# A change to a kernel

A Trainium2 kernel in Tile for eight cores. Each change is traced through the code before it is run; then its result is given, and at the end why.

## The inputs

From the reference program:

~~~python
D_MODEL = 1024
BATCH = 1
SEQ = 512
DEPTH = 1
CHUNK = 64
EPS = 1e-6
GMLP_BLOCK = 128
GMLP_GROUPS = 4
GMLP_GROUP_DIM = 128
GMLP_WIDTH = GMLP_GROUPS * GMLP_GROUP_DIM
HG_HEADS = 8
HG_DK = 128
HG_DV = D_MODEL // HG_HEADS
HG_WIDTH = HG_HEADS * HG_DK
HG_VWIDTH = HG_HEADS * HG_DV
N_BRANCH = 2
D_FF = 4 * D_MODEL
IN_SPLITS = (GMLP_WIDTH, GMLP_WIDTH, HG_WIDTH, HG_WIDTH, HG_VWIDTH, HG_VWIDTH, D_MODEL, D_MODEL)
IN_COLS = sum(IN_SPLITS)
DEPTH_2 = 2
N_A = DEPTH_2 // 2
N_B = DEPTH_2 - N_A
N_HEADS = 16
HEAD_DIM = D_MODEL // N_HEADS
CONV_W = 3
D_FF_2 = 2816
Q_BLOCK = 128
_drawn_inputs = setup_float32
def setup_float32(seed=0):
    out = dict(first_inputs(seed))
    for name, value in second_inputs(seed + 1).items():
        if name != "x":
            out[name + "_2"] = value
    return out
def setup_float32(seed=0):
    import zlib
    import numpy as np
    out = dict(_drawn_inputs(seed))
    spreads = {}
    factors = {'gmlp_ln_g': 3.265,
     'gmlp_ln_b': 8.0,
     'gmlp_bs': 2.757,
     'hg_norm_g': 2.942,
     'attn_norm_2': 3.383,
     'ffn_norm_2': 5.384,
     'kv_norm_2': 28.985,
     'k_norm_2': 31.997,
     'q_norm_2': 27.439}
    for name, (base, spread) in spreads.items():
        noise = np.random.default_rng([zlib.crc32(name.encode()), seed]).standard_normal(out[name].shape)
        drawn = base * np.exp(spread * noise) if base else spread * noise
        out[name] = __import__('jax').numpy.asarray(drawn.astype(out[name].dtype))
    for name, factor in factors.items():
        out[name] = (out[name] * factor).astype(out[name].dtype)
    return out
def setup_inputs():
    return {k: jnp.asarray(v).astype(jnp.bfloat16) for k, v in setup_float32(0).items()}
~~~

## The kernel

This version passes the check below. Parts that the changes do not touch are left out, as marked.

~~~python
import concourse.bass as bass
from concourse import mybir
F32 = mybir.dt.float32
F16 = mybir.dt.float16
BF = mybir.dt.bfloat16
ACT = mybir.ActivationFunctionType
OP = mybir.AluOpType
AX = mybir.AxisListType
RG = [list(range(8))]
ALL8 = ("core_a", "core_b", "hbm")
EPS = 1e-6
def input_shard_spec():
    return {
        "gmlp_ln_g": (None, ALL8),
        "gmlp_ln_b": (None, ALL8),
        "gmlp_ws": (None, ("core_a", "core_b"), None, None),
        "gmlp_bs": (None, ("core_a", "core_b"), None),
        "w_up_a": (None, None, ALL8),
        "w_up_b": (None, None, ALL8),
        "w_out": (None, None, ALL8),
        "norm_ffn": (None, ALL8),
        "w_ff1": (None, None, ALL8),
# ... lines 23 to 33 left out
SEGS = ((0, 256), (256, 256))
# ... lines 35 to 38 left out
class Seg:
    def __init__(self, i, t0, W, prev):
        self.i, self.t0, self.W, self.prev = i, t0, W, prev
        self.NT, self.NC = W // 128, W // 32
        self.tiles = range(t0 // 128, (t0 + W) // 128)
class Kern:
    def __init__(self, tc, ins, out, es):
        self.tc, self.nc, self.ins, self.out, self.es = tc, tc.nc, ins, out, es
        self.uid = 0
        op = lambda n, **k: es.enter_context(tc.tile_pool(name=n, bufs=1, **k))
        self.cp, self.wp, self.agp, self.rot = op("const"), op("weights"), op("ag"), op("rot")
        self.pp = op("ps", space=bass.MemoryType.PSUM)
    def id(self):
        self.uid += 1
        return self.uid
    def a(self, s, shape, dt, name):
        return self.ap_.tile(shape, dt, name="%s_%d" % (name, s.i))
    def xt(self, s):
        return self.rot.tile([128, s.W], F32, name="xres_%d" % self.id(), tag="xres", bufs=5)
    def r(self, shape, dt, tag="t"):
        n = 1
        for d in shape[1:]:
            n *= d
        by = n * mybir.dt.size(dt)
        cls, bufs = ("w2k", 8) if by > 1024 else ("w1k", 16) if by > 512 else ("w5h", 8) if by > 64 else ("tiny", 24)
        return self.rot.tile(shape, dt, name="%s_%d" % (tag, self.id()), tag=cls, bufs=bufs)
    def ps(self, shape, dt=F32):
        return self.pp.tile(list(shape), dt, name="ps_%d" % self.id(), tag="ps", bufs=8)
    def mm(self, out, lhsT, rhs, start, stop):
        return self.nc.tensor.matmul(out, lhsT, rhs, start=start, stop=stop)
    def kmm(self, out, wfn, rfn, n):
        for j in range(n):
            self.mm(out, wfn(j), rfn(j), j == 0, j == n - 1)
    def act(self, out, in_, f, **kw):
        return self.nc.scalar.activation(out, in_, f, **kw)
    def tt(self, out, a, b, op, eng=None):
        return (eng or self.nc.vector).tensor_tensor(out, a, b, op)
    def stt(self, out, in0, s, in1, op0, op1):
        return self.nc.vector.scalar_tensor_tensor(out, in0, s, in1, op0, op1)
    def ts(self, out, in0, s1, op0, s2=None, op1=OP.bypass, eng=None):
        return (eng or self.nc.vector).tensor_scalar(out, in0, s1, s2, op0, op1)
    def agt(self, shape, dt, tag):
        return self.agp.tile(shape, dt, name="%s_%d" % (tag, self.id()), tag=tag, bufs={"ag": 5}.get(tag, 2))
    def gather(self, s, srcs, stream):
        outs = [self.agt([src.shape[0], 8] + list(src.shape[1:]), dt, tag) for src, dt, tag in srcs]
        with self.tc.collective(replica_groups=RG, shared_outs=[o[:] for o in outs], sems=len(srcs), stream="%s%d" % (stream, s.i)) as cc:
            incs = [cc.remote_dma_broadcast_einops(o[:], src, remote_sem=sem, repeat="R p f -> S p R f")
                    for o, (src, _, _), sem in zip(outs, srcs, cc.sems)]
            for o, inc, sem in zip(outs, incs, cc.sems):
                cc.wait_inc(sem, inc, acquire=[o[:]])
        return outs
    def a2a(self, s, src, F, dt, tag):
        o = self.agt([128, 8, F], dt, tag)
        with self.tc.collective(replica_groups=RG, shared_outs=[o[:]], sems=1, stream="m%d" % s.i) as cc:
            (recv,) = cc.sems
            inc = cc.remote_dma_broadcast_einops(o[:], src, remote_sem=recv, rearrange="R p S f -> S p R f")
            cc.wait_inc(recv, inc, acquire=[o[:]])
        return o
    def load(self, src, shape, name, pool=None):
        t = (pool or self.wp).tile(shape, BF, name=name)
        self.nc.sync.dma_start(t[:], src)
        return t
    def consts(self):
        nc, cp = self.nc, self.cp
        self.idf = cp.tile([128, 128], F32, name="idf")
        nc.gpsimd.memset(self.idf[:], 0.0)
        nc.gpsimd.affine_select(out=self.idf[:], in_=self.idf[:], compare_op=OP.not_equal, fill=1.0, base=0,
                                pattern=[[-1, 128]], channel_multiplier=1)
        self.nhalf = cp.tile([128, 8], F32, name="nhalf")
        nc.gpsimd.memset(self.nhalf[:], -0.5)
        self.epsc = cp.tile([128, 1], F32, name="epsc")
        nc.vector.memset(self.epsc[:], EPS)
        self.idb = cp.tile([128, 128], BF, name="idb")
        nc.vector.tensor_copy(self.idb[:], self.idf[:])
        self.idh = cp.tile([128, 128], F16, name="idh")
        nc.vector.tensor_copy(self.idh[:], self.idf[:])
        self.onesf = cp.tile([128, 128], F32, name="onesf")
        nc.vector.memset(self.onesf[:], 1.0)
        self.onesb = cp.tile([128, 128], BF, name="onesb")
        nc.vector.memset(self.onesb[:], 1.0)
        self.onerow = cp.tile([128, 256], F32, name="onerow")
        nc.vector.memset(self.onerow[:], 1.0)
    def consts2(self):
        nc, cp = self.nc, self.cp
        self.tri = cp.tile([128, 32], F32, name="tri")
        self.mq = cp.tile([128, 4], F32, name="mq")
        nc.gpsimd.memset(self.tri[:], 1.0)
        nc.gpsimd.memset(self.mq[:], 0.0)
        for r in range(4):
            s = slice(32 * r, 32 * r + 32)
            nc.gpsimd.affine_select(out=self.tri[s, :], in_=self.tri[s, :], compare_op=OP.is_ge, fill=0.0, base=0,
                                    pattern=[[1, 32]], channel_multiplier=-1)
            nc.gpsimd.memset(self.mq[s, r:r + 1], 1.0)
        self.cmask = cp.tile([128, 128], BF, name="cmask")
        nc.gpsimd.memset(self.cmask[:], 0.0)
        nc.gpsimd.affine_select(out=self.cmask[:], in_=self.cmask[:], compare_op=OP.is_ge, fill=-1e30, base=0,
                                pattern=[[-1, 128]], channel_multiplier=1)
        self.blk = cp.tile([128, 128], BF, name="blk")
        nc.vector.memset(self.blk[:], 0.0)
        nc.vector.memset(self.blk[0:64, 0:64], 1.0)
        nc.vector.memset(self.blk[64:128, 64:128], 1.0)
        self.sel = cp.tile([2, 2, 128], F32, name="sel")
        nc.gpsimd.tensor_copy(self.sel[:], self.idf[0:2, 0:2].unsqueeze(2).to_broadcast([2, 2, 128]))
    def loads(self):
        nc, ins = self.nc, self.ins
        b1 = self.ap_
        gm8 = self.cp.tile([8, 128], BF, name="gm8")
# ... lines 146 to 151 left out
        def win(base, n, name):
            return self.load(wi[0, :, bass.ds(pid * n + base, n)].rearrange("(j p) n -> p j n", p=128), [128, 8, n], name, b1)
# ... lines 154 to 163 left out
        self.g_mix = self.cp.tile([128, 8], F32, name="g_mix")
        nc.vector.tensor_copy(self.g_mix[:], p[:])
        vr = self.vr = self.cp.tile([64, 128], BF, name="vrow")
# ... lines 167 to 183 left out
        self.lnraw = b1.tile([128, 2, 64], BF, name="lnraw")
        nc.sync.dma_start(self.lnraw[:, 0, :], ins["gmlp_ln_g"][0:1, :].to_broadcast([128, 64]))
        nc.sync.dma_start(self.lnraw[:, 1, :], ins["gmlp_ln_b"][0:1, :].to_broadcast([128, 64]))
        self.bsrow = b1.tile([64, 128], BF, name="bsrow")
        nc.sync.dma_start(self.bsrow[:], ins["gmlp_bs"][0, 0:1, :].to_broadcast([64, 128]))
        ws = self.ws = self.load(ins["gmlp_ws"][0, 0], [128, 128], "ws", b1)
        self.xown = self.load(ins["x"][0, :, bass.ds(pid * 128, 128)].rearrange("(t p) c -> p t c", p=128), [128, 4, 128], "xown", b1)
        self.wupa = self.load(ins["w_up_a"][0].rearrange("(j p) n -> p j n", p=64), [64, 8, 128], "wupa", b1)
        self.wupb = self.std("w_up_b", 1024, 128, b1)
        self.wout = self.std("w_out", 1024, 128, b1)
        self.wff1 = self.std("w_ff1", 1024, 512)
        self.wff2 = self.std("w_ff2", 512, 1024)
        ai = ins["a_w_in_2"]
        self.wain = [self.load(ai[0, :, bass.ds(pid * 128 + 1024 * i, 128)].rearrange("(j p) n -> p j n", p=128), [128, 8, 128], "wain%d" % i) for i in range(3)]
        self.waout = self.std("a_w_out_2", 1024, 128)
        self.wup, self.wdn = [], []
        self.ffw(0)
    def loads1(self):
        nc, b1, vr, ws = self.nc, self.ap_, self.vr, self.ws
        p = self.ps((128, 64), BF)
        nc.tensor.transpose(p[:], vr[:], self.idb[0:64, 0:64])
        vc = self.cp.tile([128, 64], F32, name="vcol")
        nc.vector.tensor_copy(vc[:], p[:])
        c = lambda i, n=128: vc[0:n, i:i + 1]
        self.g_hg, self.g_ffn, self.g_fin = c(0), c(1), c(2)
        self.g_f = [c(4), c(5)]
        self.cv_a = [c(6 + i) for i in range(3)]
        self.cv_f = [[[c(9 + 6 * m + 3 * l + i) for i in range(3)] for m in range(3)] for l in range(2)]
        self.g_kv, self.g_q1 = vc[:, 27:35], vc[:, 35:43]
        self.bf_c, self.kn_c = c(43, 2), c(44)
        self.qn_c = self.cp.tile([128, 1], F32, name="qn_c")
        self.ts(self.qn_c[:], c(45), 0.125, OP.mult)
        self.gfa = self.cp.tile([128, 1], F32, name="gfa")
        self.tt(self.gfa[:], c(2), c(3), OP.mult)
        wtp = self.ps((128, 128), BF)
        nc.tensor.transpose(wtp[:], ws[:], self.idb[:])
        self.wsT = b1.tile([128, 128], BF, name="wsT")
        nc.vector.tensor_copy(self.wsT[:], wtp[:])
        nc.vector.memset(self.wsT[64:128, 0:64], 0.0)
    def std(self, n, K, cols, pool=None):
        return self.load(self.ins[n][0].rearrange("(j p) n -> p j n", p=128), [128, K // 128, cols], "w_" + n, pool)
    def ffw(self, l):
        nc, pid = self.nc, self.pid
        fu, fd = self.ins["ffn_w_up_2"], self.ins["ffn_w_down_2"]
        self.wup.append([self.load(fu[l, :, bass.ds(pid * 352 + 2816 * i, 352)].rearrange("(j p) n -> p j n", p=128), [128, 8, 352], "wup%d%d" % (l, i)) for i in range(2)])
        dn = self.wp.tile([128, 3, 1024], BF, name="wdn%d" % l)
        nc.sync.dma_start(dn[:, 0:2, :], fd[l, 0:256, :].rearrange("(j p) n -> p j n", p=128))
        nc.sync.dma_start(dn[0:96, 2, :], fd[l, 256:352, :])
        self.wdn.append(dn)
    def loads2(self):
        nc, ins, pid = self.nc, self.ins, self.pid
        kv, qg = ins["w_kvf_2"], ins["b_w_qg_2"]
        ld = lambda src, n, c: self.load(src[:, bass.ds(pid * 128 + c, 128)].rearrange("(j p) n -> p j n", p=128), [128, 8, 128], n)
        raw = {"k": ld(kv, "wk", 0), "v": ld(kv, "wv", 1024), "q": ld(qg[0], "wq", 0), "g": ld(qg[0], "wg", 1024)}
        wf = self.wp.tile([128, 8, 2], BF, name="wf")
        nc.sync.dma_start(wf[:], kv[:, bass.ds(pid * 2 + 2048, 2)].rearrange("(j p) n -> p j n", p=128), allow_slow_non_contiguous=True)
        raw["f"] = wf
        self.wbout = self.std("b_w_out_2", 1024, 128)
        self.ffw(1)
        self.raw = raw
    def fold(self):
        self.fw = {}
        for nm, g in (("k", self.g_kv), ("v", self.g_kv), ("q", self.g_q1), ("g", self.g_q1), ("f", self.g_kv)):
            w = self.raw[nm]
            n = w.shape[2]
            o = self.wp.tile([128, 8, n], F16, name="fold_" + nm)
            self.tt(o[:], w[:], g.unsqueeze(2).to_broadcast([128, 8, n]), OP.mult)
            self.fw[nm] = o
    def rstd(self, ss, n, w):
        t = self.r([128, w], F32, "rs_t")
        self.ts(t[:], ss, 1.0 / n, OP.mult, EPS, OP.add)
        r = self.r([128, w], F32, "rs_r")
        self.nc.gpsimd.tensor_tensor(r[:], t[:], self.nhalf[:, 0:w], OP.pow)
        return r
    def bcast(self, s, r4, dest=None):
        dg = self.r([128, s.NT, 128], F32, "diag")
        self.tt(dg[:], self.idf[:].unsqueeze(1).to_broadcast([128, s.NT, 128]), r4.unsqueeze(2).to_broadcast([128, s.NT, 128]), OP.mult)
        p = self.ps((128, s.W))
        self.mm(p[:], self.onesf[:], dg[:].rearrange("p a b -> p (a b)"), True, True)
        o = dest or self.r([128, s.W], F32, "rbc")
        self.act(o[:], p[:], ACT.Copy)
        return o
    def own_stats(self, s, srcs):
        n = len(srcs)
        p = self.ps((128, s.NT * n))
        for i, (src, sc) in enumerate(srcs):
            sq = self.r([128, s.W], BF, "sq")
            if sc is None:
                self.act(sq[:], src, ACT.Square)
            else:
                self.act(sq[:], src, ACT.Square, scale=sc)
            for t in range(s.NT):
                self.mm(p[:, s.NT * i + t:s.NT * i + t + 1], sq[:, 128 * t:128 * t + 128], self.onesb[:, 0:1], True, True)
        o = self.r([128, s.NT * n], F32, "st_own")
        self.nc.vector.tensor_copy(o[:], p[:])
        return o
    def send(self, s, x, g, more=()):
        h = self.r([128, s.W], F16, "hsend")
        if g is None:
            self.nc.vector.tensor_copy(h[:], x)
        else:
            self.ts(h[:], x, g, OP.mult)
        st = self.own_stats(s, [(x, None)] + [(x, m) for m in more])
        hg, sg = self.gather(s, [(h[:], F16, "ag"), (st[:], F32, "stag")], "m")
        n = st.shape[1]
        ss = self.r([128, n], F32, "st_sum")
        self.nc.vector.tensor_reduce(ss[:], sg[:].rearrange("p r t -> p t r"), axis=AX.X, op=OP.add)
        return hg, ss
    def rs(self, s):
        o = s.o
        p = self.ps((128, s.W))
        self.kmm(p[:], lambda j: self.idh[:], lambda j: o[:, j, :], 8)
        xn = self.xt(s)
        self.tt(xn[:], p[:], s.x[:], OP.add)
        return xn
    def b1_in(self, s):
        nc = self.nc
        ss = self.r([128, s.NT], F32, "ss1")
        for k, t in enumerate(s.tiles):
            junk = self.r([128, 1024], BF, "junk")
            if k % 2 == 0:
                self.act(junk[:], self.x4[t][:], ACT.Square, accum_out=ss[:, k:k + 1])
            else:
                nc.vector.tensor_tensor_reduce(junk[:], self.x4[t][:], self.x4[t][:], 1.0, 0.0, OP.mult, OP.add, ss[:, k:k + 1])
        r1 = self.rstd(ss[:], 1024, s.NT)
        dh = self.r([128, s.NT, 2, 128], BF, "dh")
        for k in range(s.NT):
            self.ts(dh[:, k, 0, :], self.idf[:], r1[:, k:k + 1], OP.mult)
            self.stt(dh[:, k, 1, :], self.idf[:], r1[:, k:k + 1], dh[:, k, 0, :], OP.mult, OP.subtract)
        hT = s.hT = self.a(s, [128, 8, s.W], F16, "hT")
        for j in range(8):
            p = self.ps((128, s.W))
# ... lines 316 to 320 left out
            else:
                self.ts(hT[:, j, :], p[:], self.g_mix[:, j:j + 1], OP.mult)
    def proj(self, s, w, m=128):
        o = self.ps((m, s.W))
        self.kmm(o[:], lambda j: w[:, j, :], lambda j: s.hT[:, j, :], 8)
        return o
    def tproj(self, s, w, n):
        o = self.ps((128, s.NT, n))
        for t in range(s.NT):
            for j in range(8):
                self.mm(o[:, t, :], s.hT[:, j, 128 * t:128 * t + 128], w[:, j, :], j == 0, j == 7)
        return o
    def b1_proj(self, s):
        nc, W, NT = self.nc, s.W, s.NT
# ... lines 335 to 338 left out
        zqc = self.a(s, [128, W], F32, "zqc")
        self.ts(zqc[:], zq[:], -40.0, OP.max)
        zi = self.tproj(s, self.wzi, 128)
        v = s.v = self.a(s, [128, NT, 128], F32, "v")
        self.act(v[:], zi[:], ACT.Copy)
        self.hg_pre(s, zfc, zqc)
        s.vbd = self.a(s, [128, NT, 4, 128], F32, "vbd")
        for t in range(NT):
            self.tt(s.vbd[:, t], v[:, t, :].unsqueeze(1).to_broadcast([128, 4, 128]), self.mq[:].unsqueeze(2).to_broadcast([128, 4, 128]), OP.mult, nc.gpsimd)
    def b1_zvu(self, s):
        W, NT = s.W, s.NT
        zv = self.tproj(s, self.wzv, 64)
        s.gv = self.a(s, [128, NT, 64], F32, "gv")
        self.act(s.gv[:], zv[:], ACT.Gelu)
        zu = self.proj(s, self.wzu, 64)
        s.u = self.a(s, [64, W], F32, "u")
        self.act(s.u[:], zu[:], ACT.Gelu)
    def b1_ga(self, s):
        ga = self.proj(s, self.wga)
        s.tga = self.a(s, [128, s.W], F32, "tga")
        self.act(s.tga[:], ga[:], ACT.Tanh, scale=0.5)
    def b1_gb(self, s):
        gb = self.proj(s, self.wgb)
        s.tgb = self.a(s, [128, s.W], F32, "tgb")
        self.act(s.tgb[:], gb[:], ACT.Tanh, scale=0.5)
    def b1_zo(self, s):
        zo = self.proj(s, self.wzo)
        s.zoc = self.a(s, [128, s.W], F32, "zoc")
        self.ts(s.zoc[:], zo[:], -40.0, OP.max)
    def b1_x(self, s):
        p = self.ps((128, s.W), BF)
        for k, t in enumerate(s.tiles):
# ... lines 371 to 373 left out
    def softplus_neg(self, s, z, name):
        e = self.r([128, s.W], F32, "spe")
        self.act(e[:], z, ACT.Exp, scale=-1.0)
        L = self.a(s, [128, s.W], F32, name)
        self.act(L[:], e[:], ACT.Ln, bias=1.0)
        return L
    def hg_pre(self, s, zfc, zqc):
        nc, W, NC = self.nc, s.W, s.NC
        L = self.softplus_neg(s, zfc[:], "Lf")
        C = s.C = self.a(s, [128, W], F32, "C")
# ... lines 384 to 411 left out
        s.dd = self.a(s, [128, NC], F32, "dd")
# ... lines 413 to 415 left out
    def hg_core(self, s):
        nc, W, NT, NC = self.nc, s.W, s.NT, s.NC
        kt, qt, v, dd = s.kt, s.qt, s.v, s.dd
        kTp = self.ps((128, W))
        for t in range(NT):
            nc.tensor.transpose(kTp[:, 128 * t:128 * t + 128], kt[:, 128 * t:128 * t + 128], self.idf[:])
        kT = self.a(s, [128, W], F32, "kT")
        self.act(kT[:], kTp[:], ACT.Copy)
        vbd = s.vbd
        T = s.T = self.a(s, [128, NC, 128], F32, "T")
        last = (lambda c: s.prev.T[:, s.prev.NC - 1, :] if c == 0 else T[:, c - 1, :])
        for t in range(NT):
            kvp = self.ps((128, 512))
            self.mm(kvp[:], kT[:, 128 * t:128 * t + 128], vbd[:, t].rearrange("p a b -> p (a b)"), True, True)
            for r in range(4):
                c = 4 * t + r
                if c == 0 and not s.prev:
                    nc.vector.tensor_copy(T[:, 0, :], kvp[:, 0:128])
                else:
                    self.stt(T[:, c, :], last(c), dd[:, c:c + 1], kvp[:, 128 * r:128 * r + 128], OP.mult, OP.add)
        A = self.ps((128, NT, 32))
        for c in range(NC):
            t, r = c // 4, c % 4
            self.mm(A[32 * r:32 * r + 32, t, :], kt[:, 32 * c:32 * c + 32], qt[:, 32 * c:32 * c + 32], True, True)
        Abd = self.a(s, [128, NT, 128], F32, "Abd")
        nc.gpsimd.memset(Abd[:], 0.0)
        for r in range(4):
            q = slice(32 * r, 32 * r + 32)
            self.tt(Abd[q, :, q], A[q, :, :], self.tri[q, :].unsqueeze(1).to_broadcast([32, NT, 32]), OP.mult)
        s.Abd, s.last = Abd, last
    def hg_out(self, s):
        nc, W, NT, NC = self.nc, s.W, s.NT, s.NC
        v, Abd, last = s.v, s.Abd, s.last
# ... lines 449 to 470 left out
        of = self.r([128, W], F16, "of")
        self.tt(of[:], og[:], eb[:], OP.mult)
        (s.oag,) = self.gather(s, [(of[:], F16, "ag")], "m")
    def gmlp(self, s):
        nc, W, NT, gv = self.nc, s.W, s.NT, s.gv
        st = self.r([128, 2, NT], F32, "lnst")
# ... lines 477 to 480 left out
        (s.stg,) = self.gather(s, [(st[:].rearrange("p a b -> p (a b)"), F32, "stag")], "g")
    def gmlp2(self, s):
        nc, W, NT, gv, stg = self.nc, s.W, s.NT, s.gv, s.stg
        ln = self.r([128, 2 * NT], F32, "lnsum")
# ... lines 485 to 508 left out
    def b1_up(self, s):
        W = s.W
# ... lines 511 to 520 left out
        (s.mag,) = self.gather(s, [(mix[:], F16, "ag")], "m")
    def b1_out(self, s):
        xo = self.ps((128, s.W))
        self.kmm(xo[:], lambda j: self.wout[:, j, :], lambda j: s.mag[:, j, :], 8)
# ... lines 525 to 527 left out
        s.h, s.ss = self.send(s, x1[:], self.g_ffn)
    def evac(self, i, out, in_):
        if i % 2:
            self.act(out, in_, ACT.Copy)
        else:
            self.nc.vector.tensor_copy(out, in_)
    def ff(self, s):
        W, h = s.W, s.h
        rb = self.bcast(s, self.rstd(s.ss[:], 1024, s.NT)[:])
        a = self.a(s, [128, 4, W], F16, "ffact")
        for m in range(4):
            p = self.ps((128, W))
            self.kmm(p[:], lambda j: self.wff1[:, j, 128 * m:128 * m + 128], lambda j: h[:, j, :], 8)
            z = self.r([128, W], F32, "ffz")
            self.stt(z[:], p[:], 0.0, rb[:], OP.max, OP.mult)
            self.act(a[:, m, :], z[:], ACT.Square)
        s.ffa = a
    def ff2(self, s):
        W, a = s.W, s.ffa
        parts = self.a(s, [128, 8, W], F16, "parts0")
        for d in range(8):
            p = self.ps((128, W))
            self.kmm(p[:], lambda j: self.wff2[:, j, 128 * d:128 * d + 128], lambda j: a[:, j, :], 4)
            self.evac(d, parts[:, d, :], p[:])
        s.o = self.a2a(s, parts[:], s.W, F16, "ag")
    def ff_rs(self, s):
        xp = s.xp = self.rs(s)
        s.h, s.ss = self.send(s, xp[:], self.gfa[:], more=[self.g_fin])
    def l0_in(self, s):
        nc, W, NT, h = self.nc, s.W, s.NT, s.h
        r1 = self.rstd(s.ss[:, 0:NT], 1024, NT)
        q = self.r([128, NT], F32, "q4")
        self.tt(q[:], r1[:], r1[:], OP.mult)
        q2 = self.r([128, NT], F32, "q42")
        self.tt(q2[:], q[:], s.ss[:, NT:2 * NT], OP.mult)
        r2 = self.rstd(q2[:], 1024, NT)
        rr4 = self.r([128, NT], F32, "rr4")
        self.tt(rr4[:], r1[:], r2[:], OP.mult)
        rr = self.bcast(s, rr4[:])
        r1b = self.bcast(s, r1[:])
        p = [self.ps((128, W)) for _ in range(3)]
        for i in (1, 2, 0):
            self.kmm(p[i][:], lambda j: self.wain[i][:, j, :], lambda j: h[:, j, :], 8)
        cs = self.r([128, W], F32, "cs")
        self.tt(cs[:], p[1][:], rr[:], OP.mult)
        ch0 = self.r([128, W], F32, "ch0")
        self.tt(ch0[:], p[2][:], cs[:], OP.mult)
        ch = s.ch = self.a(s, [128, 2 + W], F32, "ch")
        self.halo(s, ch[:, 0:2], s.prev and s.prev.ch[:, s.prev.W:s.prev.W + 2])
        self.tt(ch[:, 2:2 + W], ch0[:], rr[:], OP.mult)
        bs = self.r([128, W], F32, "bs_")
        self.tt(bs[:], p[0][:], rr[:], OP.mult)
        cvo = self.r([128, W], F32, "cvo")
        self.conv(s, ch, self.cv_a, cvo[:], 128)
        u = self.r([128, W], F16, "uu")
        self.tt(u[:], cvo[:], bs[:], OP.mult)
        x2 = self.xt(s)
        self.stt(x2[:], s.xp[:], self.g_fin, r1b[:], OP.mult, OP.mult)
        s.x = x2
        (s.uag,) = self.gather(s, [(u[:], F16, "ag")], "m")
    def halo(self, s, dst, src):
        if s.prev:
            self.nc.vector.tensor_copy(dst, src)
        else:
            self.nc.vector.memset(dst, 0.0)
    def conv(self, s, src, taps, out, n):
        W = s.W
        t0 = self.r([128, W], F32, "cv0")
        self.act(t0[0:n, :], src[0:n, 2:2 + W], ACT.Copy, scale=taps[2][0:n, :])
        t1 = self.r([128, W], F32, "cv1")
        self.stt(t1[0:n, :], src[0:n, 1:1 + W], taps[1][0:n, :], t0[0:n, :], OP.mult, OP.add)
        self.stt(out, src[0:n, 0:W], taps[0][0:n, :], t1[0:n, :], OP.mult, OP.add)
    def l0_out(self, s):
        xo = self.ps((128, s.W))
        self.kmm(xo[:], lambda j: self.waout[:, j, :], lambda j: s.uag[:, j, :], 8)
        xn = self.xt(s)
        self.tt(xn[:], xo[:], s.x[:], OP.add)
        s.x = xn
        s.h, s.ss = self.send(s, xn[:], self.g_f[0])
    def ffn(self, s, l):
        nc, W, h = self.nc, s.W, s.h
        rb = self.bcast(s, self.rstd(s.ss[:], 1024, s.NT)[:])
        g = self.a(s, [128, 3, W], F16, "ffg%d" % l)
        wa, wg = self.wup[l]
        am = self.a(s, [128, 3, 2 + W], F32, "am%d" % l)
        for m, n in ((slice(0, 2), 128), (2, 96)):
            self.halo(s, am[0:n, m, 0:2], s.prev and s.prev.am[0:n, m, s.prev.W:s.prev.W + 2])
        s.am = am
        for m in range(3):
            n = 128 if m < 2 else 96
            pa = self.ps((n, W))
            self.kmm(pa[:], lambda j: wa[:, j, 128 * m:128 * m + n], lambda j: h[:, j, :], 8)
            self.tt(am[0:n, m, 2:2 + W], pa[:], rb[0:n, :], OP.mult)
            cv = self.r([128, W], F32, "cvout")
            self.conv(s, am[:, m, :], self.cv_f[l][m], cv[0:n, :], n)
            si = self.r([128, W], F32, "si")
            self.act(si[0:n, :], cv[0:n, :], ACT.Silu)
            sr = self.r([128, W], F32, "sr")
            self.tt(sr[0:n, :], si[0:n, :], rb[0:n, :], OP.mult, nc.gpsimd)
            pg = self.ps((n, W))
            self.kmm(pg[:], lambda j: wg[:, j, 128 * m:128 * m + n], lambda j: h[:, j, :], 8)
            self.tt(g[0:n, m, :], pg[:], sr[0:n, :], OP.mult)
        s.g = g
    def down(self, s, l):
        W, g = s.W, s.g
        parts = self.a(s, [128, 8, W], F16, "parts%d" % (l + 1))
        dn = self.wdn[l]
        for d in range(8):
            p = self.ps((128, W))
            for m in range(3):
                n = 128 if m < 2 else 96
                self.mm(p[:], dn[0:n, m, 128 * d:128 * d + 128], g[0:n, m, :], m == 0, m == 2)
            self.evac(d, parts[:, d, :], p[:])
        s.o = self.a2a(s, parts[:], s.W, F16, "ag")
    def ffn_rs(self, s, l):
        s.x = self.rs(s)
        if l == 0:
            s.h, s.ss = self.send(s, s.x[:], None)
    def l1_tiles(self):
        A = self.ap_.tile
        self.nb = [A([128, 512], F32, name="nb%d" % h) for h in range(2)]
        self.kn = A([128, 512], F16, name="kn")
        self.vs = A([128, 4, 128], F16, name="vs")
    def l1_proj(self, s):
        nc, W, NT, h = self.nc, s.W, s.NT, s.h
        sl = slice(s.t0, s.t0 + W)
        r4 = self.rstd(s.ss[:], 1024, NT)
        rb = self.bcast(s, r4[:])
        def proj(nm, m=128):
            o = self.ps((m, W))
            self.kmm(o[:], lambda j: self.fw[nm][:, j, :], lambda j: h[:, j, :], 8)
            z = self.r([m, W], F32, "pj_" + nm)
            self.tt(z[:], o[:], rb[0:m, :], OP.mult)
            return z
        fz = proj("f", 2)
        fz2 = self.r([2, W], F32, "fz2")
        self.ts(fz2[:], fz[:], self.bf_c, OP.add, -40.0, OP.max)
        fe = self.r([2, W], F32, "fe")
        self.act(fe[:], fz2[:], ACT.Exp, scale=-1.0)
        fl = self.r([2, W], F32, "fl")
        self.act(fl[:], fe[:], ACT.Ln, bias=1.0)
        c = s.c = self.a(s, [2, W], F32, "cc")
        init = s.prev.c[:, s.prev.W - 1:s.prev.W] if s.prev else 0.0
        nc.vector.tensor_tensor_scan(c[:], self.onerow[0:2, 0:W], fl[:], init, OP.mult, OP.add)
        def hnorm(nm, gc, out):
            z = proj(nm)
            sq = self.r([128, W], BF, "sq")
            self.act(sq[:], z[:], ACT.Square)
            p = self.ps((128, W))
            self.mm(p[:], self.blk[:], sq[:], True, True)
            l = self.r([128, W], F32, "hn_l")
            self.act(l[:], p[:], ACT.Ln, scale=1.0 / 64, bias=self.epsc[:])
            e = self.r([128, W], F32, "hn_e")
            self.act(e[:], l[:], ACT.Exp, scale=-0.5)
            self.stt(out, z[:], gc, e[:], OP.mult, OP.mult)
        hnorm("k", self.kn_c, self.kn[:, sl])
        s.qn = self.a(s, [128, W], F16, "qn")
        hnorm("q", self.qn_c[:], s.qn[:])
        for hd in range(2):
            p = self.ps((128, W))
            self.mm(p[:], self.sel[:, hd, :], c[:], True, True)
            self.act(self.nb[hd][:, sl], p[:], ACT.Copy)
        vp = self.ps((128, NT, 128))
        for t in range(NT):
            for j in range(8):
                self.mm(vp[:, t, :], h[:, j, 128 * t:128 * t + 128], self.fw["v"][:, j, :], j == 0, j == 7)
        self.tt(self.vs[:, s.t0 // 128:s.t0 // 128 + NT, :], vp[:], r4[:].unsqueeze(2).to_broadcast([128, NT, 128]), OP.mult)
        gs = proj("g")
        s.tg = self.a(s, [128, W], F32, "tg")
        self.act(s.tg[:], gs[:], ACT.Tanh, scale=0.5)
    def l1_score(self, s):
        nc = self.nc
        s.P = []
        for k, i in enumerate(s.tiles):
            for hd in range(2):
                hs = slice(64 * hd, 64 * hd + 64)
                n = 128 * (i + 1)
                S = self.ps((128, n))
                self.mm(S[:], s.qn[hs, 128 * k:128 * k + 128], self.kn[hs, 0:n], True, False)
                self.mm(S[:, 128 * i:n], self.idb[:], self.cmask[:], False, True)
                sc = self.r([128, 512], F32, "sS")
                m = self.r([128, 1], F32, "sM")
                nc.vector.tensor_tensor_reduce(sc[:, 0:n], S[:], self.nb[hd][:, 0:n], 1.0, -3e38, OP.add, OP.max, m[:])
                nm = self.r([128, 1], F32, "sN")
                self.ts(nm[:], m[:], -1.0, OP.mult)
                P = self.r([128, 512], F16, "sP")
                rsum = self.r([128, 1], F32, "sR")
                self.act(P[:, 0:n], sc[:, 0:n], ACT.Exp, bias=nm[:], accum_out=rsum[:])
                s.P.append((P, rsum))
    def l1_att(self, s):
        nc = self.nc
        oT = self.r([128, s.W], F16, "oT")
        for k, i in enumerate(s.tiles):
            q = slice(128 * k, 128 * k + 128)
            ot = self.ps((128, 128))
            n = 128 * (i + 1)
            for hd in range(2):
                hs = slice(64 * hd, 64 * hd + 64)
                P, rsum = s.P[2 * k + hd]
                ri = self.r([128, 1], F32, "sI")
                nc.vector.reciprocal(ri[:], rsum[:])
                Pn = self.r([128, 512], F16, "sPn")
                self.ts(Pn[:, 0:n], P[:, 0:n], ri[:], OP.mult)
                tp = self.ps((128, n), F16)
                for j in range(i + 1):
                    nc.tensor.transpose(tp[:, 128 * j:128 * j + 128], Pn[:, 128 * j:128 * j + 128], self.idh[:])
                PT = self.r([128, 512], F16, "sPT")
                self.evac(hd, PT[:, 0:n], tp[:])
                for j in range(i + 1):
                    self.mm(ot[hs, :], self.vs[:, j, hs], PT[:, 128 * j:128 * j + 128], j == 0, j == i)
            self.stt(oT[:, q], s.tg[:, q], 1.0, ot[:], OP.add, OP.mult)
        (s.oag,) = self.gather(s, [(oT[:], F16, "ag")], "m")
    def l1_out(self, s):
        xo = self.ps((128, s.W))
        self.kmm(xo[:], lambda j: self.wbout[:, j, :], lambda j: s.oag[:, j, :], 8)
# ... lines 743 to 745 left out
        s.h, s.ss = self.send(s, xn[:], self.g_f[1])
    def finish(self, s):
        nc, W, NT = self.nc, s.W, s.NT
        xb = self.r([128, W], BF, "fin_b")
# ... lines 750 to 760 left out
    def build(self):
        segs = []
        for i, (t0, W) in enumerate(SEGS):
            segs.append(Seg(i, t0, W, segs[-1] if segs else None))
        def each(*fs):
            for f in fs:
                for s in segs:
                    f(s)
        with self.tc.manual_schedule():
            self.consts()
            with self.tc.tile_pool(name="b1", bufs=1, reuse_waits="tile") as self.ap_:
                self.loads()
                each(self.b1_in)
                self.consts2()
                self.lng = self.ap_.tile([128, 2, 64], F32, name="lng")
                self.nc.gpsimd.tensor_copy(self.lng[:], self.lnraw[:])
                self.loads1()
                each(self.b1_proj, self.b1_zvu, self.gmlp, self.hg_core, self.b1_ga, self.b1_gb, self.gmlp2,
                     self.b1_zo, self.b1_x, self.hg_out, self.b1_up, self.b1_out)
            self.ap_ = self.es.enter_context(self.tc.tile_pool(name="b2", bufs=1, reuse_waits="tile"))
            self.wp = self.es.enter_context(self.tc.tile_pool(name="w2", bufs=1, reuse_waits="tile"))
            self.loads2()
            self.l1_tiles()
            each(self.ff, self.ff2, self.ff_rs, self.l0_in, self.l0_out)
            self.fold()
            each(lambda s: self.ffn(s, 0), lambda s: self.down(s, 0), lambda s: self.ffn_rs(s, 0),
                 self.l1_proj, self.l1_score, self.l1_att, self.l1_out,
                 lambda s: self.ffn(s, 1), lambda s: self.down(s, 1), lambda s: self.ffn_rs(s, 1), self.finish)
~~~

## The check

Each version is built for the chip and then run in the instruction-level simulator with its race detector on. The run must end, and the outputs must be finite and agree with the reference within bounds. A version can fail by a data race, a semaphore race, a deadlock, NaN or inf, wrong values, a read of memory that it has not written, or a refusal by the build. The simulator fills memory that was never written with NaN and refuses most reads of bytes that still belong to an earlier tile. Tile gives a tile its slot at its first write; tiles of one tag take their slots in the order in which the code first writes them, while other ready work may be reordered; a deadlock over slots is found when the kernel is built.

## Change 1, to the kernel above

~~~diff
--- before.py
+++ after.py
@@ -53,6 +53,8 @@
         return self.uid
     def a(self, s, shape, dt, name):
         return self.ap_.tile(shape, dt, name="%s_%d" % (name, s.i))
+    def r2(self, s, shape, dt, tag):
+        return self.ap_.tile(shape, dt, name="%s_%d" % (tag, self.id()), tag=tag, bufs=len(SEGS))
     def xt(self, s):
         return self.rot.tile([128, s.W], F32, name="xres_%d" % self.id(), tag="xres", bufs=5)
     def r(self, shape, dt, tag="t"):
@@ -94,6 +96,8 @@
             inc = cc.remote_dma_broadcast_einops(o[:], src, remote_sem=recv, rearrange="R p S f -> S p R f")
             cc.wait_inc(recv, inc, acquire=[o[:]])
         return o
+    def table(self, name):
+        self.nc.scalar.preload_act_table_set(name)
     def load(self, src, shape, name, pool=None):
         t = (pool or self.wp).tile(shape, BF, name=name)
         self.nc.sync.dma_start(t[:], src)
@@ -121,14 +125,11 @@
     def consts2(self):
         nc, cp = self.nc, self.cp
         self.tri = cp.tile([128, 32], F32, name="tri")
-        self.mq = cp.tile([128, 4], F32, name="mq")
         nc.gpsimd.memset(self.tri[:], 1.0)
-        nc.gpsimd.memset(self.mq[:], 0.0)
         for r in range(4):
             s = slice(32 * r, 32 * r + 32)
             nc.gpsimd.affine_select(out=self.tri[s, :], in_=self.tri[s, :], compare_op=OP.is_ge, fill=0.0, base=0,
                                     pattern=[[1, 32]], channel_multiplier=-1)
-            nc.gpsimd.memset(self.mq[s, r:r + 1], 1.0)
         self.cmask = cp.tile([128, 128], BF, name="cmask")
         nc.gpsimd.memset(self.cmask[:], 0.0)
         nc.gpsimd.affine_select(out=self.cmask[:], in_=self.cmask[:], compare_op=OP.is_ge, fill=-1e30, base=0,
@@ -188,9 +189,9 @@
         nc.sync.dma_start(self.bsrow[:], ins["gmlp_bs"][0, 0:1, :].to_broadcast([64, 128]))
         ws = self.ws = self.load(ins["gmlp_ws"][0, 0], [128, 128], "ws", b1)
         self.xown = self.load(ins["x"][0, :, bass.ds(pid * 128, 128)].rearrange("(t p) c -> p t c", p=128), [128, 4, 128], "xown", b1)
-        self.wupa = self.load(ins["w_up_a"][0].rearrange("(j p) n -> p j n", p=64), [64, 8, 128], "wupa", b1)
-        self.wupb = self.std("w_up_b", 1024, 128, b1)
-        self.wout = self.std("w_out", 1024, 128, b1)
+        self.wupa = self.load(ins["w_up_a"][0].rearrange("(j p) n -> p j n", p=64), [64, 8, 128], "wupa")
+        self.wupb = self.std("w_up_b", 1024, 128)
+        self.wout = self.std("w_out", 1024, 128)
         self.wff1 = self.std("w_ff1", 1024, 512)
         self.wff2 = self.std("w_ff2", 512, 1024)
         ai = ins["a_w_in_2"]
@@ -241,10 +242,9 @@
         self.wbout = self.std("b_w_out_2", 1024, 128)
         self.ffw(1)
         self.raw = raw
-    def fold(self):
-        self.fw = {}
-        for nm, g in (("k", self.g_kv), ("v", self.g_kv), ("q", self.g_q1), ("g", self.g_q1), ("f", self.g_kv)):
-            w = self.raw[nm]
+    def fold(self, names):
+        for nm in names:
+            w, g = self.raw[nm], self.g_q1 if nm in "qg" else self.g_kv
             n = w.shape[2]
             o = self.wp.tile([128, 8, n], F16, name="fold_" + nm)
             self.tt(o[:], w[:], g.unsqueeze(2).to_broadcast([128, 8, n]), OP.mult)
@@ -285,10 +285,14 @@
             self.ts(h[:], x, g, OP.mult)
         st = self.own_stats(s, [(x, None)] + [(x, m) for m in more])
         hg, sg = self.gather(s, [(h[:], F16, "ag"), (st[:], F32, "stag")], "m")
-        n = st.shape[1]
-        ss = self.r([128, n], F32, "st_sum")
-        self.nc.vector.tensor_reduce(ss[:], sg[:].rearrange("p r t -> p t r"), axis=AX.X, op=OP.add)
-        return hg, ss
+        return hg, sg
+    def sums(self, s):
+        ss = self.r([128, s.ss.shape[2]], F32, "st_sum")
+        self.nc.vector.tensor_reduce(ss[:], s.ss[:].rearrange("p r t -> p t r"), axis=AX.X, op=OP.add)
+        return ss
+    def rb(self, s):
+        s.r4 = self.rstd(self.sums(s)[:], 1024, s.NT)
+        return self.bcast(s, s.r4[:])
     def rs(self, s):
         o = s.o
         p = self.ps((128, s.W))
@@ -305,7 +309,9 @@
                 self.act(junk[:], self.x4[t][:], ACT.Square, accum_out=ss[:, k:k + 1])
             else:
                 nc.vector.tensor_tensor_reduce(junk[:], self.x4[t][:], self.x4[t][:], 1.0, 0.0, OP.mult, OP.add, ss[:, k:k + 1])
-        r1 = self.rstd(ss[:], 1024, s.NT)
+        s.r1 = self.rstd(ss[:], 1024, s.NT)
+    def b1_hT(self, s):
+        r1 = s.r1
         dh = self.r([128, s.NT, 2, 128], BF, "dh")
         for k in range(s.NT):
             self.ts(dh[:, k, 0, :], self.idf[:], r1[:, k:k + 1], OP.mult)
@@ -342,9 +348,6 @@
         v = s.v = self.a(s, [128, NT, 128], F32, "v")
         self.act(v[:], zi[:], ACT.Copy)
         self.hg_pre(s, zfc, zqc)
-        s.vbd = self.a(s, [128, NT, 4, 128], F32, "vbd")
-        for t in range(NT):
-            self.tt(s.vbd[:, t], v[:, t, :].unsqueeze(1).to_broadcast([128, 4, 128]), self.mq[:].unsqueeze(2).to_broadcast([128, 4, 128]), OP.mult, nc.gpsimd)
     def b1_zvu(self, s):
         W, NT = s.W, s.NT
         zv = self.tproj(s, self.wzv, 64)
@@ -421,12 +424,13 @@
             nc.tensor.transpose(kTp[:, 128 * t:128 * t + 128], kt[:, 128 * t:128 * t + 128], self.idf[:])
         kT = self.a(s, [128, W], F32, "kT")
         self.act(kT[:], kTp[:], ACT.Copy)
-        vbd = s.vbd
         T = s.T = self.a(s, [128, NC, 128], F32, "T")
         last = (lambda c: s.prev.T[:, s.prev.NC - 1, :] if c == 0 else T[:, c - 1, :])
         for t in range(NT):
             kvp = self.ps((128, 512))
-            self.mm(kvp[:], kT[:, 128 * t:128 * t + 128], vbd[:, t].rearrange("p a b -> p (a b)"), True, True)
+            for r in range(4):
+                q = slice(32 * r, 32 * r + 32)
+                self.mm(kvp[:, 128 * r:128 * r + 128], kT[q, 128 * t:128 * t + 128], v[q, t, :], True, True)
             for r in range(4):
                 c = 4 * t + r
                 if c == 0 and not s.prev:
@@ -533,18 +537,23 @@
             self.nc.vector.tensor_copy(out, in_)
     def ff(self, s):
         W, h = s.W, s.h
-        rb = self.bcast(s, self.rstd(s.ss[:], 1024, s.NT)[:])
         a = self.a(s, [128, 4, W], F16, "ffact")
+        ps = []
         for m in range(4):
+            if m == 3:
+                rb = self.rb(s)
             p = self.ps((128, W))
+            ps.append(p)
             self.kmm(p[:], lambda j: self.wff1[:, j, 128 * m:128 * m + 128], lambda j: h[:, j, :], 8)
+        for m in range(4):
+            p = ps[m]
             z = self.r([128, W], F32, "ffz")
             self.stt(z[:], p[:], 0.0, rb[:], OP.max, OP.mult)
             self.act(a[:, m, :], z[:], ACT.Square)
         s.ffa = a
     def ff2(self, s):
         W, a = s.W, s.ffa
-        parts = self.a(s, [128, 8, W], F16, "parts0")
+        parts = self.r2(s, [128, 8, W], F16, "parts")
         for d in range(8):
             p = self.ps((128, W))
             self.kmm(p[:], lambda j: self.wff2[:, j, 128 * d:128 * d + 128], lambda j: a[:, j, :], 4)
@@ -555,19 +564,20 @@
         s.h, s.ss = self.send(s, xp[:], self.gfa[:], more=[self.g_fin])
     def l0_in(self, s):
         nc, W, NT, h = self.nc, s.W, s.NT, s.h
-        r1 = self.rstd(s.ss[:, 0:NT], 1024, NT)
-        q = self.r([128, NT], F32, "q4")
-        self.tt(q[:], r1[:], r1[:], OP.mult)
-        q2 = self.r([128, NT], F32, "q42")
-        self.tt(q2[:], q[:], s.ss[:, NT:2 * NT], OP.mult)
-        r2 = self.rstd(q2[:], 1024, NT)
-        rr4 = self.r([128, NT], F32, "rr4")
-        self.tt(rr4[:], r1[:], r2[:], OP.mult)
-        rr = self.bcast(s, rr4[:])
-        r1b = self.bcast(s, r1[:])
-        p = [self.ps((128, W)) for _ in range(3)]
+        p = {}
         for i in (1, 2, 0):
+            p[i] = self.ps((128, W))
             self.kmm(p[i][:], lambda j: self.wain[i][:, j, :], lambda j: h[:, j, :], 8)
+            if i == 2:
+                ss = self.sums(s)
+                t = self.r([128, 2 * NT], F32, "l0t")
+                self.ts(t[:, 0:NT], ss[:, 0:NT], 1.0 / 1024, OP.mult, EPS, OP.add)
+                t2 = self.r([128, NT], F32, "l0t2")
+                self.ts(t2[:], ss[:, NT:2 * NT], 1.0 / 1024, OP.mult)
+                self.stt(t[:, NT:2 * NT], t[:, 0:NT], EPS, t2[:], OP.mult, OP.add)
+                r12 = self.r([128, 2 * NT], F32, "l0r")
+                nc.gpsimd.tensor_tensor(r12[:], t[:], self.nhalf[:, 0:2 * NT], OP.pow)
+                rr = self.bcast(s, r12[:, NT:2 * NT])
         cs = self.r([128, W], F32, "cs")
         self.tt(cs[:], p[1][:], rr[:], OP.mult)
         ch0 = self.r([128, W], F32, "ch0")
@@ -581,10 +591,11 @@
         self.conv(s, ch, self.cv_a, cvo[:], 128)
         u = self.r([128, W], F16, "uu")
         self.tt(u[:], cvo[:], bs[:], OP.mult)
+        (s.uag,) = self.gather(s, [(u[:], F16, "ag")], "m")
+        r1b = self.bcast(s, r12[:, 0:NT])
         x2 = self.xt(s)
         self.stt(x2[:], s.xp[:], self.g_fin, r1b[:], OP.mult, OP.mult)
         s.x = x2
-        (s.uag,) = self.gather(s, [(u[:], F16, "ag")], "m")
     def halo(self, s, dst, src):
         if s.prev:
             self.nc.vector.tensor_copy(dst, src)
@@ -606,31 +617,37 @@
         s.h, s.ss = self.send(s, xn[:], self.g_f[0])
     def ffn(self, s, l):
         nc, W, h = self.nc, s.W, s.h
-        rb = self.bcast(s, self.rstd(s.ss[:], 1024, s.NT)[:])
         g = self.a(s, [128, 3, W], F16, "ffg%d" % l)
         wa, wg = self.wup[l]
-        am = self.a(s, [128, 3, 2 + W], F32, "am%d" % l)
+        am = self.r2(s, [128, 3, 2 + W], F32, "am")
         for m, n in ((slice(0, 2), 128), (2, 96)):
             self.halo(s, am[0:n, m, 0:2], s.prev and s.prev.am[0:n, m, s.prev.W:s.prev.W + 2])
         s.am = am
-        for m in range(3):
-            n = 128 if m < 2 else 96
-            pa = self.ps((n, W))
-            self.kmm(pa[:], lambda j: wa[:, j, 128 * m:128 * m + n], lambda j: h[:, j, :], 8)
-            self.tt(am[0:n, m, 2:2 + W], pa[:], rb[0:n, :], OP.mult)
+        N = (128, 128, 96)
+        def up(w, m):
+            p = self.ps((N[m], W))
+            self.kmm(p[:], lambda j: w[:, j, 128 * m:128 * m + N[m]], lambda j: h[:, j, :], 8)
+            return p
+        pa = [up(wa, m) for m in range(3)]
+        rb = self.rb(s)
+        for m, n in enumerate(N):
+            self.tt(am[0:n, m, 2:2 + W], pa[m][:], rb[0:n, :], OP.mult)
+        pg = [up(wg, m) for m in range(3)]
+        sr = []
+        for m, n in enumerate(N):
             cv = self.r([128, W], F32, "cvout")
             self.conv(s, am[:, m, :], self.cv_f[l][m], cv[0:n, :], n)
             si = self.r([128, W], F32, "si")
             self.act(si[0:n, :], cv[0:n, :], ACT.Silu)
-            sr = self.r([128, W], F32, "sr")
-            self.tt(sr[0:n, :], si[0:n, :], rb[0:n, :], OP.mult, nc.gpsimd)
-            pg = self.ps((n, W))
-            self.kmm(pg[:], lambda j: wg[:, j, 128 * m:128 * m + n], lambda j: h[:, j, :], 8)
-            self.tt(g[0:n, m, :], pg[:], sr[0:n, :], OP.mult)
+            sr.append(si)
+        for m, n in enumerate(N):
+            z = self.r([128, W], F32, "sr")
+            self.tt(z[0:n, :], sr[m][0:n, :], rb[0:n, :], OP.mult)
+            self.tt(g[0:n, m, :], pg[m][:], z[0:n, :], OP.mult)
         s.g = g
     def down(self, s, l):
         W, g = s.W, s.g
-        parts = self.a(s, [128, 8, W], F16, "parts%d" % (l + 1))
+        parts = self.r2(s, [128, 8, W], F16, "parts")
         dn = self.wdn[l]
         for d in range(8):
             p = self.ps((128, W))
@@ -651,15 +668,23 @@
     def l1_proj(self, s):
         nc, W, NT, h = self.nc, s.W, s.NT, s.h
         sl = slice(s.t0, s.t0 + W)
-        r4 = self.rstd(s.ss[:], 1024, NT)
-        rb = self.bcast(s, r4[:])
         def proj(nm, m=128):
             o = self.ps((m, W))
             self.kmm(o[:], lambda j: self.fw[nm][:, j, :], lambda j: h[:, j, :], 8)
+            return o
+        def scaled(nm, o, m=128):
             z = self.r([m, W], F32, "pj_" + nm)
             self.tt(z[:], o[:], rb[0:m, :], OP.mult)
             return z
-        fz = proj("f", 2)
+        pf, pk, pq = proj("f", 2), proj("k"), proj("q")
+        rb = self.rb(s)
+        r4 = s.r4
+        vp = self.ps((128, NT, 128))
+        for t in range(NT):
+            for j in range(8):
+                self.mm(vp[:, t, :], h[:, j, 128 * t:128 * t + 128], self.fw["v"][:, j, :], j == 0, j == 7)
+        pg = proj("g")
+        fz = scaled("f", pf, 2)
         fz2 = self.r([2, W], F32, "fz2")
         self.ts(fz2[:], fz[:], self.bf_c, OP.add, -40.0, OP.max)
         fe = self.r([2, W], F32, "fe")
@@ -669,8 +694,8 @@
         c = s.c = self.a(s, [2, W], F32, "cc")
         init = s.prev.c[:, s.prev.W - 1:s.prev.W] if s.prev else 0.0
         nc.vector.tensor_tensor_scan(c[:], self.onerow[0:2, 0:W], fl[:], init, OP.mult, OP.add)
-        def hnorm(nm, gc, out):
-            z = proj(nm)
+        def hnorm(nm, o, gc, out):
+            z = scaled(nm, o)
             sq = self.r([128, W], BF, "sq")
             self.act(sq[:], z[:], ACT.Square)
             p = self.ps((128, W))
@@ -680,21 +705,17 @@
             e = self.r([128, W], F32, "hn_e")
             self.act(e[:], l[:], ACT.Exp, scale=-0.5)
             self.stt(out, z[:], gc, e[:], OP.mult, OP.mult)
-        hnorm("k", self.kn_c, self.kn[:, sl])
+        hnorm("k", pk, self.kn_c, self.kn[:, sl])
         s.qn = self.a(s, [128, W], F16, "qn")
-        hnorm("q", self.qn_c[:], s.qn[:])
+        hnorm("q", pq, self.qn_c[:], s.qn[:])
         for hd in range(2):
             p = self.ps((128, W))
             self.mm(p[:], self.sel[:, hd, :], c[:], True, True)
             self.act(self.nb[hd][:, sl], p[:], ACT.Copy)
-        vp = self.ps((128, NT, 128))
-        for t in range(NT):
-            for j in range(8):
-                self.mm(vp[:, t, :], h[:, j, 128 * t:128 * t + 128], self.fw["v"][:, j, :], j == 0, j == 7)
         self.tt(self.vs[:, s.t0 // 128:s.t0 // 128 + NT, :], vp[:], r4[:].unsqueeze(2).to_broadcast([128, NT, 128]), OP.mult)
-        gs = proj("g")
+        gs = scaled("g", pg)
         s.tg = self.a(s, [128, W], F32, "tg")
-        self.act(s.tg[:], gs[:], ACT.Tanh, scale=0.5)
+        s.gs = gs
     def l1_score(self, s):
         nc = self.nc
         s.P = []
@@ -717,6 +738,7 @@
     def l1_att(self, s):
         nc = self.nc
         oT = self.r([128, s.W], F16, "oT")
+        self.act(s.tg[:], s.gs[:], ACT.Tanh, scale=0.5)
         for k, i in enumerate(s.tiles):
             q = slice(128 * k, 128 * k + 128)
             ot = self.ps((128, 128))
@@ -767,22 +789,49 @@
                 for s in segs:
                     f(s)
         with self.tc.manual_schedule():
+            self.table("natural_log_exp_and_others")
             self.consts()
             with self.tc.tile_pool(name="b1", bufs=1, reuse_waits="tile") as self.ap_:
                 self.loads()
                 each(self.b1_in)
+                each(self.b1_hT)
                 self.consts2()
+                each(self.b1_proj)
+                self.table("gelu_and_others")
+                each(self.b1_zvu, self.gmlp)
+                self.loads1()
                 self.lng = self.ap_.tile([128, 2, 64], F32, name="lng")
-                self.nc.gpsimd.tensor_copy(self.lng[:], self.lnraw[:])
-                self.loads1()
-                each(self.b1_proj, self.b1_zvu, self.gmlp, self.hg_core, self.b1_ga, self.b1_gb, self.gmlp2,
-                     self.b1_zo, self.b1_x, self.hg_out, self.b1_up, self.b1_out)
+                self.nc.vector.tensor_copy(self.lng[:], self.lnraw[:])
+                A, B = segs
+                self.hg_core(A)
+                each(self.b1_ga)
+                self.hg_core(B)
+                each(self.b1_gb)
+                self.table("natural_log_exp_and_others")
+                each(self.b1_zo)
+                for s in segs:
+                    self.gmlp2(s)
+                    self.hg_out(s)
+                each(self.b1_x, self.b1_up, self.b1_out)
+            self.wp = self.es.enter_context(self.tc.tile_pool(name="w2", bufs=1, reuse_waits="tile"))
             self.ap_ = self.es.enter_context(self.tc.tile_pool(name="b2", bufs=1, reuse_waits="tile"))
-            self.wp = self.es.enter_context(self.tc.tile_pool(name="w2", bufs=1, reuse_waits="tile"))
             self.loads2()
             self.l1_tiles()
-            each(self.ff, self.ff2, self.ff_rs, self.l0_in, self.l0_out)
-            self.fold()
-            each(lambda s: self.ffn(s, 0), lambda s: self.down(s, 0), lambda s: self.ffn_rs(s, 0),
-                 self.l1_proj, self.l1_score, self.l1_att, self.l1_out,
-                 lambda s: self.ffn(s, 1), lambda s: self.down(s, 1), lambda s: self.ffn_rs(s, 1), self.finish)
+            self.fw = {}
+            each(self.ff)
+            self.fold("k")
+            each(self.ff2)
+            self.fold("v")
+            each(self.ff_rs)
+            self.fold("qf")
+            each(self.l0_in)
+            self.table("silu_and_others")
+            each(self.l0_out)
+            each(lambda s: self.ffn(s, 0))
+            self.fold("g")
+            each(lambda s: self.down(s, 0))
+            self.table("natural_log_exp_and_others")
+            each(lambda s: self.ffn_rs(s, 0), self.l1_proj, self.l1_score)
+            self.table("silu_and_others")
+            each(self.l1_att, self.l1_out)
+            each(lambda s: self.ffn(s, 1), lambda s: self.down(s, 1), lambda s: self.ffn_rs(s, 1), self.finish)
~~~

### Trace

1. Hunks, in order.
- `r2`: new allocator in `ap_`, one tag with `bufs=len(SEGS)` = 2.
- `table`: ScalarE table preload.
- `consts2`: `mq` and its memsets go.
- `wupa`, `wupb`, `wout`: move from pool `b1` to `weights`.
- `fold(names)`: the folds are split.
- `send` returns the raw `stag` tile; `sums` and `rb` reduce it later.
- `b1_in` is cut into `b1_in` and `b1_hT`, with `s.r1` between them.
- `vbd` goes; `hg_core` uses four matmuls with 32 rows each per t, into one `kvp`.
- `ff`, `l0_in`, `ffn`, `l1_proj`: projections are issued before the scale; more `ps` tiles are live.
- `parts` and `am` become tags with two slots.
- `l0_in`: new rstd algebra; the gather moves before `x2`.
- Tanh moves to `l1_att`, with `s.gs` held in a rotating slot.
- `build`: new order; `w2` is opened before `b2`.

2. `r2`. `parts`: ff2(A) takes slot 0, ff2(B) slot 1, down(A,0) slot 0 again, and down(B,1) slot 1 last. Each earlier `parts` is read by its `a2a`, which is issued before the next stage writes. `am`: ffn(A,0) takes slot 0, ffn(B,0) slot 1 and reads `s.prev.am` from slot 0; ffn(A,1) retakes slot 0 after those reads. No later read of an old tile exists. A tile is 4096 bytes for `parts` and 3·258·4 = 3096 for `am`, so `b2` shrinks by four `parts` and two `am`.

3. `table` calls a method whose behaviour is not printed. The set names match names or patterns of the Trainium skill for the exp/ln and gelu sets; for the silu name the skill does not say. Nothing more can be drawn from it.

4. `mq` and `vbd`. Printed users of `mq` were only `consts2` and the `vbd` loop; `vbd` had only `hg_core`. Both users are removed. `b1_proj`, `hg_pre` and `hg_out` are partly left out, so an unseen use is not judged.

5. Weights. The three tiles add 3·2048 = 6144 bytes to `weights`, and `b1` loses the same plus two `vbd` of 4096 bytes. `b2` lost 16384 + 6192 bytes. Both phases have less in total than before.

6. `sums`. Does a third `stag` tile come while two are live? b1_out(A), b1_out(B) take two; ff(A), ff(B) reduce both before ff_rs sends. ff_rs's two are reduced in `l0_in`, l0_out's in ffn 0, ffn_rs's in `l1_proj`, l1_out's in ffn 1. Two slots suffice. `s.ss.shape[2]` is n of `[128, 8, n]`.

7. `s.r1` is written in `b1_in` for both segments and read in `b1_hT`; two live tiles of 24 tiny ones. Closed by `s.r1 = self.rstd(...)`.

8. `hg_core`. W = 256, NT = 2. For t = 0, `kvp = self.ps((128, 512))` is 2048 bytes per partition: exactly one PSUM bank. Then:
- r = 0: `kT[0:32, 0:128]`, `v[0:32, 0, :]` to `kvp[:, 0:128]`, row tile 0.
- r = 1: partitions 32:64 to `kvp[:, 128:256]`, row tile 32.
- r = 2: partitions 64:96 to columns 256:384.
- r = 3: partitions 96:128 to columns 384:512, row tile 96.
The operands match in partitions, and the values equal the masked product. With `start=True` each clears the bank's written-bits, but no group accumulates, so the bits do no harm.

9. Does anything order the four writes? They are consecutive matmuls from different row tiles, each writing all 128 partitions of one bank. Under the Trainium skill's page on TensorE, matmuls on different row groups run concurrently, starting about 4 ns apart. Its PSUM page says that different row tiles cannot access one bank at the same time, that software must order them, and that such a pair raises a collision. Disjoint columns do not help: the conflict is by bank and quadrant. Tile gives two TensorE instructions only queue order, which is not enough across row tiles. No wait, and no other instruction of the code, stands between r = 0 and r = 1. The same holds at t = 1 and for segment B.

10. Do older lines show this pattern? `A[32 * r:32 * r + 32, t, :]` uses all 128 contraction rows, with different column tiles: disjoint quadrants. In `l1_score` the 64-row matmul and the `idb` matmul share rows, and each head has its own `S`. `ot[hs, :]` differs by column tile. The old `kvp` had one matmul of 128 rows. So the row-tiled shared bank is new.

11. `l0_in`. t0 = ss0/1024 + EPS; the second half is EPS·t0 + ss1/1024. The old r1·r2 equals (t0·(ss1/(1024·t0) + EPS))^-0.5, the same value. `nhalf[:, 0:4]` fits 8 columns. `r12` is live through the later `r1b`.

12. PSUM counts. `ff`: three products, a broadcast, a fourth: 5. `ffn`: three `pa`, a broadcast, three `pg`: 7. `l1_proj`: pf, pk, pq, broadcast, vp, pg, then two norms: at most 8, with the broadcast and pf already read. The eight banks hold.

13. `s.gs` is a 1024-byte tile of `w1k`. After gs(A) come 13 tiles of l1_proj(B), then eight `sP`, before the Tanh. Strict rotation over 16 would put the third `sP` on gs(A), whose reader is later: a cycle. But slots come from the free pool; the live ones are two `gs` and eight `sP`, 10 of 16. This stays a lesser risk.

14. Order. `fold` writes k, v, q, f, g before `l1_proj`. `loads1` comes before `gmlp2`, and `lng` is written before it too; `gmlp` and `hg_pre` are partly unseen. `tg` is written in `l1_att` before its `stt`.

15. Ranking: the certain finding is the four row tiles writing one `kvp` bank with only queue order between them, met in hg_core(A) at t = 0. The `gs` slot cycle is possible only if slots rotate strictly. The forecast is a PSUM bank conflict reported as a race.

Verdict before the run: it fails with a data race (chance of passing: 10 in 100).

### Result

The version failed with a data race.

~~~text
concourse.bass_interp.WorkerRaceCondition: Worker process crashed during simulation: 1 (exit code 1), 2 (exit code 1), 3 (exit code 1), 4 (exit code 1), 5 (exit code 1), 6 (exit code 1), 7 (exit code 1), 8 (exit code 1)
Worker 1 raised bass_rust.PsumBankConflict: PSUM bank conflict (core 0): PE WRITE(ps_67_613) and the earlier PE WRITE(ps_67_613) both use PSUM bank 2, partitions 0-31, and nothing orders them: the earlier instruction is PE instruction #361 and engine PE is only synchronized with PE instructions through #360. PSUM collision: two Tensor Engine matmuls from different row tiles (stationary operands at SBUF partitions 0 and 32, tiling mode 32x128) write the same PSUM bank quadrant (partitions 0-127 and 0-127) without ordering. The PE array runs different row tiles of one tiling mode concurrently; o [cut]
Prior Instruction I-614 :  PE Matmult wait:S[Activation_88]>=31 out=[dt.float32@ps_67_613_set:[[512, 128], [1, 128]]] in=[dt.float32@v_0_400_set:[[256, 32], [1, 128]], dt.float32@kT_0_610_set:[[256, 32], [1, 128]]] start_tensor_calc=True stop_tensor_calc=True tile_size=(32, 128) tile_position=(0, 0)  layer=timed_kernel
Current Instruction I-615 :  PE Matmult out=[dt.float32@ps_67_613_set+128:[[512, 128], [1, 128]]] in=[dt.float32@v_0_400_set+8192:[[256, 32], [1, 128]], dt.float32@kT_0_610_set+8192:[[256, 32], [1, 128]]] start_tensor_calc=True stop_tensor_calc=True tile_size=(32, 128) tile_position=(32, 0)  layer=timed_kernel
Prior Instruction Traceback:
File "kernel.py", line 38, in kernel
Kern(tc, ins, outs[0], es).build()
File "kernel.py", line 806, in build
self.hg_core(A)
File "kernel.py", line 433, in hg_core
self.mm(kvp[:, 128 * r:128 * r + 128], kT[q, 128 * t:128 * t + 128], v[q, t, :], True, True)
~~~

## Trying a fix

Step 9 found this: I-614 (`r = 0`, tile position (0, 0)) and I-615 (`r = 1`, (32, 0)) write `ps_67_613` in bank 2, while PE is synchronized only through #360, not #361. The message is cut after "concurrently". Each row tile needs its own `ps` tile.

~~~diff
--- before.py
+++ after.py
@@ -428,14 +428,13 @@
         last = (lambda c: s.prev.T[:, s.prev.NC - 1, :] if c == 0 else T[:, c - 1, :])
         for t in range(NT):
-            kvp = self.ps((128, 512))
-            for r in range(4):
-                q = slice(32 * r, 32 * r + 32)
-                self.mm(kvp[:, 128 * r:128 * r + 128], kT[q, 128 * t:128 * t + 128], v[q, t, :], True, True)
             for r in range(4):
                 c = 4 * t + r
+                q = slice(32 * r, 32 * r + 32)
+                kvp = self.ps((128, 128))
+                self.mm(kvp[:], kT[q, 128 * t:128 * t + 128], v[q, t, :], True, True)
                 if c == 0 and not s.prev:
-                    nc.vector.tensor_copy(T[:, 0, :], kvp[:, 0:128])
+                    nc.vector.tensor_copy(T[:, 0, :], kvp[:])
                 else:
-                    self.stt(T[:, c, :], last(c), dd[:, c:c + 1], kvp[:, 128 * r:128 * r + 128], OP.mult, OP.add)
+                    self.stt(T[:, c, :], last(c), dd[:, c:c + 1], kvp[:], OP.mult, OP.add)
         A = self.ps((128, NT, 32))
         for c in range(NC):
~~~

Live `ps` tiles occupy different banks, and a reused bank waits for the VectorE read of its earlier product, so no two row tiles write one bank unordered. Each segment now takes eight product tiles instead of two from the eight slots. Every one is released by a `tensor_copy` or `stt` that needs no later matmul, so no cycle arises. The remaining risk is a second fault, in the table loads or unseen lines, hidden by this early stop. Chance of passing: 83 in 100.

The patched version passed the check.

The pass confirms that a `ps` tile for each row tile removes the conflict at every product of `hg_core`, and that the eight product tiles per segment cause no slot deadlock; the patched version was not run on a chip. The patch cures the fault and keeps the change's unmasked products. It gives up one bank holding four products: more slots are taken, so a later product may wait for an earlier VectorE read.

## Why change 1 failed

The Trainium skill's PSUM page decides: different row tiles may not write one bank and quadrant at once, and software must order them. Before the change, each `kvp` took one matmul over all 128 rows, so there was no second row tile. A chip would be harmed too: the page reports measured collisions for two row tiles in one bank and quadrant, error 1004 at four or more columns; these write 128.

The trace in hindsight. The trace's forecast was right, and steps 8 and 9 decided it. Step 13's counts hold: l1_proj(B) makes 13 `w1k` tiles (diag, rbc, pj_f, fz2, fe, fl, three each for k and q, and gs; the 512-byte `sq` falls in `w5h`), and each of the two segments makes four `sP` of 1024 bytes, eight in all. The patched version keeps those lines, so the lesser risk did not come about. Step 12's list for `l1_proj` leaves out the two `sel` products, so ten `ps` tiles are made there, not eight; the earliest are read by then, and its conclusion stands. Steps 4 and 14 leaned on partly unseen functions.

To carry over. When one matmul is split into several over partition slices of the contraction, check that matmuls from different row tiles of one tiling mode do not write the same PSUM bank quadrant without something that orders the second after the first has completed, since disjoint columns and queue order do not protect them.
